# A change to a kernel

A Trainium2 kernel in raw Bass. Each change is traced through the code before it is run; then its result is given, and at the end why.

## The inputs

From the reference program:

~~~python
D_MODEL = 1024
BATCH = 1
SEQ = 256
DEPTH = 2
CTX_LEN = 256
GRID_W = 64
MLA_HEADS = 8
QK_NOPE_DIM = 64
QK_ROPE_DIM = 32
QK_HEAD_DIM = QK_NOPE_DIM + QK_ROPE_DIM
V_HEAD_DIM = 64
Q_LORA_RANK = 256
KV_LORA_RANK = 128
MLA_OUT = MLA_HEADS * V_HEAD_DIM
CONV_DIM = 512
CONV_K = 3
IN_SPLITS = [Q_LORA_RANK,
             Q_LORA_RANK + KV_LORA_RANK,
             Q_LORA_RANK + KV_LORA_RANK + QK_ROPE_DIM,
             Q_LORA_RANK + KV_LORA_RANK + QK_ROPE_DIM + CONV_DIM,
             Q_LORA_RANK + KV_LORA_RANK + QK_ROPE_DIM + 2 * CONV_DIM]
D_IN = Q_LORA_RANK + KV_LORA_RANK + QK_ROPE_DIM + 3 * CONV_DIM
KV_COL_START = Q_LORA_RANK
KV_COL_END = Q_LORA_RANK + KV_LORA_RANK + QK_ROPE_DIM
MIX_WIDTH = MLA_OUT + CONV_DIM
D_FF = 2816
N_MOD = 9
ROPE_BASE = 10000.0
EPS = 1e-6
Q_BLOCK = 128
ATTN_SCALE = 1.0 / math.sqrt(QK_HEAD_DIM)
HEAD_DIM = 64
ROPE_THETA = 10000.0
NEG_INF = -1e30
NA_HEADS = 8
NA_WIN_H = 8
NA_WIN_W = 16
DIFF_HEADS = 4
SWA_BLOCK = 128
def setup_inputs(seed=0):
    out = dict(first_inputs(seed))
    for name, value in second_inputs(seed + 1).items():
        if name != "x":
            out[name + "_2"] = value
    return out
def setup_inputs(seed=0):
    import zlib
    import numpy as np
    out = dict(_drawn_inputs(seed))
    spreads = {}
    factors = {'ctx': 3.274,
     'b_ada': 2.979,
     'q_norm_w': 8.0,
     'kv_norm_w': 8.0,
     'norm1_g_2': 5.319,
     'norm2_g_2': 4.097,
     'na_rpb_2': 8.0,
     'diff_lambda_2': 4.436,
     'diff_subln_g_2': 4.998,
     'swa_sink_2': 8.0}
    for name, (base, spread) in spreads.items():
        noise = np.random.default_rng([zlib.crc32(name.encode()), seed]).standard_normal(out[name].shape)
        drawn = base * np.exp(spread * noise) if base else spread * noise
        out[name] = __import__('jax').numpy.asarray(drawn.astype(out[name].dtype))
    for name, factor in factors.items():
        out[name] = (out[name] * factor).astype(out[name].dtype)
    return out
~~~

## The kernel

This version passes the check below. Parts that the changes do not touch are left out, as marked.

~~~python
from contextlib import ExitStack
from functools import lru_cache
import concourse.bass as bass
import numpy as np
from concourse import mybir
F32 = mybir.dt.float32
F32R = mybir.dt.float32r
U32 = mybir.dt.uint32
BF16 = mybir.dt.bfloat16
ALU = mybir.AluOpType
ACT = mybir.ActivationFunctionType
AX = mybir.AxisListType.X
P = 128
D = 1024
KC = D // P
TL, TC = 256, 256
T = TL + TC
LAT, CTX = slice(0, TL), slice(TL, T)
# ... lines 19 to 23 left out
QK, NOPE, ROPE, VD = 96, 64, 32, 64
# ... lines 25 to 36 left out
GRID = 64
NA_H, NA_W = 8, 16
HD = 64
# ... lines 40 to 42 left out
PH, NKEYS, TOPK = 8, 128, 16
# ... lines 44 to 53 left out
SUB = 8
BLOCK = 16
GROUP = 8
UP_BANKS = (0, 1, 6)
KEY_BANK, TURN_BANK = 2, 7
OUT_BANKS = 6
X_BANKS = ((0, 1), (6, 7))
WORK = 22016
# ... lines 62 to 80 left out
ORDER = {0: (3, 2, 0, 1), 1: (0, 1)}
PICKED = 3
DENSE = {0: 3 * P, 1: TL}
# ... lines 84 to 88 left out
def routing_units(l):
    tile, between, blocks = (16, 2, DENSE[0] // BLOCK) if l == 0 else (28, 4, DENSE[1] // BLOCK)
    first = tile * len(ORDER[l])
    tiles = [range(j * tile, j * tile + tile) for j in range(len(ORDER[l]))]
    gates = [range(first + b * between, first + b * between + between) for b in range(blocks)]
    return tiles, gates, range(first + blocks * between, NKEYS)
# ... lines 95 to 97 left out
def routing_panels(l):
    tiles, gates, rest = routing_units(l)
# ... lines 100 to 115 left out
def picked_places():
    tiles, gates, rest = routing_units(0)
# ... lines 118 to 121 left out
def picked_unit(place):
    kind, k, c = place
    tiles, gates, rest = routing_units(0)
# ... lines 125 to 145 left out
    before = [k for k in range(q) if row_buffer(k) == row_buffer(q)]
# ... lines 147 to 149 left out
    before = row_before(q)[0]
# ... lines 151 to 156 left out
def split_beside(l):
    tiles, gates, rest = routing_units(l)
    return [units[-1] for units in gates] if l == 1 else list(rest[1:-2:2])
# ... lines 160 to 167 left out
    before = 0 if l == 0 else NKEYS - len(split_beside(0))
# ... lines 169 to 176 left out
class Plan:
    def __init__(self):
# ... lines 179 to 203 left out
        for l, name in ((0, "even"), (1, "odd")):
# ... lines 205 to 215 left out
            for j in range(len(tiles)):
                self.key_unit[l, j] = self.use(name, f"peer_keys_{l}", 0, UNIT, 16 + keys[j] + 3)
                first = 0 if j == 0 else tiles[j - 1][keys_at(l, j - 1)] // 2
# ... lines 219 to 248 left out
class Steps:
    def __init__(self, eng, sem):
        self.eng, self.sem, self.n = eng, sem, 0
# ... lines 252 to 256 left out
    def link(self, ins):
        self.count(ins)
        self.wait()
def first_places():
    at, out = 0, []
    for first, last, width in PAIR_BLOCKS:
# ... lines 263 to 265 left out
def wait_for(eng, sem, value):
    if value > 0:
        eng.wait_ge(sem, value)
def spread(ap, axis, n):
    ap = ap.unsqueeze(axis)
    return ap.to_broadcast([n if i == axis else s for i, s in enumerate(ap.shape)])
def build(nc, d, out_dram, stop=None):
    plan = Plan()
    lay, n_params = param_layout()
    with ExitStack() as ctx:
        sb = lambda name, shape: ctx.enter_context(nc.sbuf_tensor(name, shape, F32))
        sem = lambda name: ctx.enter_context(nc.semaphore(name))
# ... lines 278 to 280 left out
        def high_low(name, shape, at, floats=0):
            return nc.alloc_sbuf_tensor_at(name, shape, F32R, offset=at + 4 * floats)
# ... lines 283 to 285 left out
        work, work_at = placed("work", [P, WORK])
        ring_low = high_low("weight_ring_low", [P, SLOTS, UNIT], ring_at)
        h_low = high_low("h_low", [P, KC, T], h_at)
# ... lines 289 to 300 left out
        ps = [ctx.enter_context(nc.psum_tensor(f"bank{b}", [P, 512], F32)) for b in range(BANKS)]
        gates_dram = nc.dram_tensor("gates", [T // BLOCK, P, NKEYS * BLOCK], F32, kind="Internal").ap()
# ... lines 303 to 362 left out
        lora_ready, conv_input, conv_ready = sem("lora_ready"), sem("conv_input"), sem("conv_ready")
        scores_done, max_ready, exp_done = sem("scores_done"), sem("max_ready"), sem("exp_done")
        probs_turned, turned_copied = sem("probs_turned"), sem("turned_copied")
        probs_joined = sem("probs_joined")
        outs_done, rows_ready = sem("outs_done"), sem("rows_ready")
        inverses_ready, pairs_scaled = sem("inverses_ready"), sem("pairs_scaled")
        inverses_turned, inverses_copied = sem("inverses_turned"), sem("inverses_copied")
# ... lines 370 to 376 stand in the diff
        gelu_ready = sem("gelu_ready")
        gelu_stored = [sem(f"gelu_stored{b}") for b in range(2)]
        gelu_loaded = [sem(f"gelu_loaded{b}") for b in range(4)]
        gate_spread, gate_copied, x_turned, final_loaded = sem("gate_spread"), sem("gate_copied"), sem("x_turned"), sem("final_loaded")
        final_added, final_weighted, final_squared, final_bias = (sem(f"final_{n}") for n in ("added", "weighted", "squared", "bias"))
        final_rooted, final_inverted, first_scaled, second_scaled = (sem(n) for n in ("final_rooted", "final_inverted", "first_scaled", "second_scaled"))
# ... lines 383 to 515 left out
        cand, cand2 = (work[:, pick_at2 + k * PH * SUMS:pick_at2 + (k + 1) * PH * SUMS].rearrange("p (h n) -> p h n", h=PH) for k in range(2))
        same = nc.alloc_sbuf_tensor_at("same", [P, PH, TOPK, TOPK], BF16, offset=work_at + 4 * pick_at2)
        keyed = nc.alloc_sbuf_tensor_at("keyed", [P, PH, TOPK, TOPK], BF16, offset=work_at + 4 * pick_at2 + 2 * PH * TOPK * TOPK)
        places = nc.alloc_sbuf_tensor_at("places", [P, 2, PH, TOPK], BF16, offset=work_at + 4 * (pick_at2 + HP * NKEYS))
# ... lines 520 to 525 left out
        routed = take(3, T)
        peer_high_at = 15744
        gelu_at = peer_high_at + KC * T
        gelu_parts = {l: work[:, gelu_at:gelu_at + 4 * t].rearrange("p (a b t) -> p a b t", a=2, b=2) for l, t in ((0, DENSE[0]), (1, T))}
        assert gelu_at + 4 * T <= WORK
        peer_h_high = high_low("peer_h_high", [P, KC, T], work_at, peer_high_at)
        query_w_high = high_low("query_w_high", [P, 2, UNIT], work_at, down_at)
# ... lines 533 to 541 stand in the diff
        gelu_far = h[:, 0:4, :].rearrange("p (a b) t -> p a b t", a=2)
        gates_size = DENSE[0] * GROUP
        gate_part = lambda at: work[:, at:at + gates_size].rearrange("p (b f k) -> p b f k", b=DENSE[0] // BLOCK, f=GROUP)
        gate_first = gate_part(0), gate_part(HP * T)
        near_at = gates_size
        gelu_nears[0] = work[:, near_at:near_at + 4 * DENSE[0]].rearrange("p (a b t) -> p a b t", a=2, b=2)
        first_low_at = near_at + 4 * DENSE[0]
        row0 = HP * T - HP * P - D
        assert first_low_at + DENSE[0] <= row0
        down_ats = {0: HP * T + gates_size, 1: down_at}
        down_highs = {l: high_low(f"down_high_{l}", [P, 2, 2, D], work_at, down_ats[l]) for l in range(2)}
        assert down_at + 4 * D <= peer_high_at
        hidden_high = high_low("hidden_high", [P, 2, 2, T], work_at, peer_high_at)
        hidden_low = high_low("hidden_low", [P, 2, 2, T], work_at, peer_high_at + 4 * T)
        first_hidden = high_low("first_hidden", [P, 4, TL], work_at, down_at + 4 * D)
        first_high = high_low("first_high", [P, DENSE[0]], work_at, down_ats[0] + 4 * D)
        first_low = high_low("first_low", [P, DENSE[0]], work_at, first_low_at)
        assert down_at + 4 * D + 4 * TL <= peer_high_at and down_ats[0] + 4 * D + DENSE[0] <= peer_high_at
# ... lines 560 to 606 left out
        def weight_unit(name, s, k):
            if name[:3] == "ffn":
                return plan.in_unit[name][k]
            first = dict(mix="in_{}", even="even_in", odd="odd_in", peer="peer_q_{}")[name.split("_")[0]]
# ... lines 611 to 742 left out
        def _(sp):
            first = lay["ident"][0]
            sp.dma_start(params[:, first:], d["params"][:, first:]).then_inc(params_loaded, 16)
            sp.dma_start(x[:, :, LAT], d["x"]).then_inc(x_loaded, 16)
# ... lines 747 to 756 left out
            def peer_loads(name, l, t):
                nt, b0, t0, p0 = t // P, at[name]["peer"], at[name]["ptile"], plan.panel0[name]
                t = DENSE[l]
                e0, blocks, stored0 = b0 * NKEYS, t // BLOCK, b0 * DENSE[0] // BLOCK
                gates, up = routing_units(l)[1], routing_panels(l)[2]
# ... lines 762 to 765 left out
                def store_gates(b):
                    sp.wait_ge(gates_copied, 4 * (stored0 + b + 1))
                    sp.dma_start(gates_dram[b], gate_tile[:, b % 2].rearrange("p f k -> p (f k)")).then_inc(gates_stored[b % 2], 16)
                def load_gelu(m):
                    sp.wait_ge(gelu_stored[m % 2], 16 * (b0 * PAIRS // 2 + m // 2 + 1))
                    dst = gelu_nears[l] if m % 4 < 2 else gelu_far
                    sp.dma_start(dst[:, m % 2, :, 0:t], gelu_dram[m, :, :, 0:t]).then_inc(gelu_loaded[m % 4], 16)
                def load_gates(g, half):
                    part = slice(half * blocks // 2, (half + 1) * blocks // 2)
                    src = gates_dram[part, :, g * GROUP * BLOCK:(g + 1) * GROUP * BLOCK].rearrange("b s k -> s b k")
                    sp.dma_start(gates_in(l, g)[:, part].rearrange("p b f k -> p b (f k)"), src).then_inc(gates_loaded[g % 2], 16)
# ... lines 777 to 781 left out
                for u in range(plan.up_unit[l, 0] + SLOTS, down0 + SLOTS):
# ... lines 783 to 787 left out
                    if u - SLOTS in pair_of:
# ... lines 789 to 795 left out
                        for half in range(2):
                            if kept == blocks and j == gates_kept + half + (1 if l == 1 else 2):
                                for b in range(2):
                                    sp.wait_ge(gates_stored[b], 16 * (stored0 + (blocks if l == 0 or half else blocks // 2)) // 2)
# ... lines 800 to 824 left out
            while u < len(plan.loads) and plan.loads[u][0] in names:
                name = plan.loads[u][0]
                if u == plan.in_unit["ffn1_0"][2]:
                    sp.dma_start(params[:, 0:first], d["params"][:, 0:first]).then_inc(tables_loaded, 16)
# ... lines 829 to 855 left out
        def _(pe):
            mm = nc.tensor.matmul
# ... lines 858 to 865 left out
            def first_products(name, s, blocks):
                r0, n0 = at[name]["rounds"], at[name]["normed"] - KC
                high, w_high = high_of(name)
# ... lines 869 to 1012 left out
            def out_product(name, t):
                b0, order, high = at[name]["parts"], parts_order(name), parts_high[name]
                p0, j0 = at[name]["pooled"], at[name]["pooled_proj"]
                def proj_ready(dc):
                    if dc < pooled_proj(name):
                        pe.wait_ge(proj_pooled, j0 + dc + 1)
                    else:
                        pe.wait_ge(proj_split, b0 - j0 + dc - pooled_proj(name) + 1)
                late = len(parts_of(name)[0][max(parts_of(name)[0])])
                def product(dc, places):
                    slot = proj_unit(name, dc) % SLOTS
                    for k in places:
# ... lines 1025 to 1027 left out
                        elif dc == 0 or k >= KC - late:
                            pe.wait_ge(parts_split, b0 - p0 + k - len(pooled_parts(name)) + 1)
# ... lines 1030 to 1045 left out
            def attention(name, beside_first_scores=lambda: None):
                jobs, dsts, subs = job_lists[name]
                n, m0, ns = 2 * len(jobs), at[name]["tile"], len(subs)
                def scores(i):
# ... lines 1050 to 1052 left out
                    mm(ps[m % 4][:, 0:j["nk"]], j["q"][q], j["k"], start=True, stop=True).then_inc(scores_done, 1)
# ... lines 1054 to 1132 left out
            def h_projections(name, s, specs, p=0):
                f0, r0 = at[name]["free"], at[name]["rounds"]
                high = high_of(name)[0]
# ... lines 1136 to 1150 left out
            def value_rows(name, s, k0, width, p, tiles, half=None, bank0=None):
                f0, r0, per = at[name]["free"], at[name]["rounds"], UNIT // width
                bank0 = p if bank0 is None else bank0
                high = high_of(name)[0]
# ... lines 1155 to 1221 left out
            def peer_stage(name, s):
# ... lines 1223 to 1226 left out
                t, b0 = DENSE[l], at[name]["peer"]
                blocks, e0, g0 = t // BLOCK, b0 * NKEYS, b0 * DENSE[0] // BLOCK
                tiles, gates, rest = routing_units(l)
                down_high = down_highs[l]
                def key_scores(j):
# ... lines 1232 to 1237 left out
                    for b in range(4):
                        for k in range(4):
                            hp = 4 * b + k
                            i = mm(ps[KEY_BANK + b][:, k * P:k * P + P], pq[:, tt, hp, :], block_of(u, hp), start=True, stop=True)
                        i.then_inc(panel_done, 1)
                def turn_h():
                    pe.wait_ge(keys_scored, 4 * (t0 + 1))
                    for k, part in enumerate((peer_h_high, h_low)):
                        for kc in range(KC):
                            i = nc.tensor.transpose(ps[KEY_BANK + 2 * k + kc // 4][:, kc % 4 * P:kc % 4 * P + P],
                                                    part[:, kc, picked_tokens].bitcast(F32), ident)
                    i.then_inc(h_turned, 1)
                def turn_picks(j, dense):
                    pe.wait_ge(picks_ready, t0 + j + 1)
                    wait_for(pe, routed_copied, r0 + dense)
                    for k in range(3):
                        i = nc.tensor.transpose(ps[TURN_BANK][:, k * P:k * P + P], picks[:, k].rearrange("p a b -> p (a b)"), ident)
                    i.then_inc(panel_done, 1)
# ... lines 1256 to 1261 stand in the diff
                        for k in range(4):
                            i = mm(ps[bank][:, k * P:k * P + P], second_mark[:, q % 2, 4 * c + k], first_mark[:, q % 2, 4 * c + k],
                                   start=True, stop=True)
                        i.then_inc(gates_done, 1)
                def up(n):
                    slot = plan.up_unit[l, n // 2] % SLOTS
                    if n in split_beside(l):
                        pe.wait_ge(up_split_dve, splits_before(l) + split_beside(l).index(n) + 1)
                    else:
                        pe.wait_ge(up_split, pool_splits(l, gates, n))
                    if n >= 3:
                        pe.wait_ge(gelu_ready, e0 + n - 2)
                    for kc in range(KC):
                        w = slice(n % 2 * D + kc * P, n % 2 * D + kc * P + P)
                        o = split_product(ps[UP_BANKS[n % 3]][:, 0:t], up_high[:, n % 3, kc * P:kc * P + P], ring_low[:, slot, w],
                                          peer_h_high[:, kc, 0:t], h_low[:, kc, 0:t], kc == 0, kc == KC - 1)
# ... lines 1278 to 1297 left out
                def rows_product(n, half, tiles=range(2)):
                    m, k, slot, high, low = down_parts(n)
# ... lines 1300 to 1304 left out
                def chunk_product(n, dc):
                    m, k, slot, high, low = down_parts(n)
# ... lines 1307 to 1358 left out
                pe.wait_ge(gates_copied, 4 * (g0 + blocks))
# ... lines 1360 to 1375 left out
        def _(act):
            A = nc.scalar.activation
            def round_unit(name, s, k):
# ... lines 1379 to 1384 left out
                A(unit_high(name, k), ring[:, u % SLOTS, :], ACT.Copy).then_inc(in_rounded, 1)
# ... lines 1386 to 1407 left out
            def norm_stage(name, s):
# ... lines 1409 to 1415 left out
                if "next" in s:
# ... lines 1417 to 1419 left out
                    high = high_of(s["next"][0])[0]
                    for kc in range(KC):
# ... lines 1422 to 1428 left out
                        A(high[:, kc, 0:t], h[:, kc, 0:t], ACT.Copy).then_inc(h_rounded, 1)
                    round_unit(*s["next"], 2)
            def ffn_stage(name, s):
                t, f0, p0 = s["t"], at[name]["ffn"] * FC, plan.panel0[name]
                o0, q0 = at[name]["ffn"] * KC, p0 + 2 * FC
                def round_out(v):
# ... lines 1435 to 1441 left out
                    A(out_part(v), ring[:, u % SLOTS, 0:FH * P], ACT.Copy).then_inc(out_rounded, 1)
                def round_chunk(f):
# ... lines 1444 to 1449 left out
                    A(ffn_high(f)[:, 0:t], ffn_hidden[:, f, 0:t], ACT.Copy).then_inc(ffn_rounded, 1)
# ... lines 1451 to 1484 left out
            def round_part(name, kc):
                w = T if name in ("mix_0", "even") else TL
                A(parts_high[name][:, kc, 0:w], h[:, kc, 0:w], ACT.Copy).then_inc(parts_rounded, 1)
            def round_proj(name, dc):
# ... lines 1489 to 1492 left out
                A(proj_weights(name, dc), ring[:, u % SLOTS, dc % 2 * D:dc % 2 * D + D], ACT.Copy).then_inc(proj_rounded, 1)
# ... lines 1494 to 1502 left out
            def attention(name):
# ... lines 1504 to 1527 left out
                def copy_inverses(p):
# ... lines 1529 to 1531 left out
                    A(rows_of(name)[:, p % 2].rearrange("p a b -> p (a b)"), ps[6 + p % 2][:, TL:2 * TL], ACT.Copy).then_inc(inverses_copied, 1)
                def copy_sub(q):
                    r = turns_before_sub(name, q)
                    act.wait_ge(probs_turned, r + 1)
                    A(subs[q], ps[4 + r % 2][:, 0:2 * P], ACT.Copy, scale=sub_gain).then_inc(turned_copied, 1)
# ... lines 1537 to 1578 left out
            def root(name, k, dst, panel, bank, cols, width):
                act.wait_ge(panel_done, plan.panel0[name] + panel + 1)
                A(dst, ps[bank][:, 0:cols], ACT.Sqrt, bias=eps[:, 0:1], scale=1.0 / width).then_inc(root_ready, 1)
            def mix_stage(name, s):
# ... lines 1583 to 1605 left out
                for tt in range(4):
                    act.wait_ge(panel_done, plan.panel0[name] + 28 + tt + 1)
                    A(mla_v[:, tt, :], ps[(28 + tt) % BANKS][:, :], ACT.Copy).then_inc(values_copied, 1)
# ... lines 1609 to 1615 left out
            def final_norm():
# ... lines 1617 to 1624 left out
                def scale_rows(tt):
# ... lines 1626 to 1628 left out
                    A(rows, rows, ACT.Copy, scale=row_scale[:, tt:tt + 1]).then_inc(first_scaled, 1)
# ... lines 1630 to 1636 left out
            def peer_stage(name, s):
                l, t, t0, p0 = s["l"], s["t"], at[name]["ptile"], plan.panel0[name]
                t, b0 = DENSE[l], at[name]["peer"]
                blocks, e0, g0 = t // BLOCK, b0 * NKEYS, b0 * DENSE[0] // BLOCK
                keys, picked, up, behind = routing_panels(l)
                tiles, gates, rest = routing_units(l)
                gelu_out, gate_tile, down_high = gelu_parts[l], gate_tiles[l], down_highs[l]
                def round_up(n):
# ... lines 1645 to 1648 left out
                    A(up_high[:, n % 3, :], ring[:, u % SLOTS, n % 2 * D:n % 2 * D + D], ACT.Copy).then_inc(up_rounded, 1)
                def gelu(n):
                    act.wait_ge(panel_done, p0 + 16 + up[n] + 1)
                    wait_for(act, gelu_stored[n // 2 % 2], 16 * (b0 * PAIRS // 2 + n // 4))
# ... lines 1653 to 1655 left out
                def copy_keys(tt):
                    for b in range(4):
                        act.wait_ge(panel_done, p0 + 16 + keys[tt] + b + 1)
                        A(sc[:, 4 * b:4 * b + 4, :].rearrange("p a b -> p (a b)"), ps[KEY_BANK + b][:, :], ACT.Copy).then_inc(keys_scored, 1)
                def copy_gates(q):
                    b = q // 2
                    if q % 2 == 0:
                        wait_for(act, gates_stored[b % 2], 16 * (g0 // 2 + b // 2))
                    for c in range(2 * (q % 2), 2 * (q % 2) + 2):
# ... lines 1665 to 1670 stand in the diff
                    round_up(n)
                def weigh_marks(q):
                    act.wait_ge(marks_ready, 2 * g0 + q + 1)
                    for k in range(SUB):
                        token = q * SUB + k
                        i = A(first_mark[:, q % 2, k, :], first_mark[:, q % 2, k, :], ACT.Copy, scale=routed[:, 2, token:token + 1])
                    i.then_inc(marks_weighted, 1)
                def copy_rows():
                    act.wait_ge(h_turned, 1)
                    for k in range(2):
                        A(picked_h[:, 4 * k:4 * k + 4, :], ps[KEY_BANK + k][:, :].rearrange("p (a b) -> p a b", a=4), ACT.Copy)\
                            .then_inc(rows_half, 1)
                copy_keys(0)
                for j, units in enumerate(tiles):
# ... lines 1685 to 1698 left out
                    A(routed[:, :, tt * P:tt * P + P], ps[TURN_BANK][:, 0:3 * P].rearrange("p (a b) -> p a b", b=P),
                      ACT.Copy).then_inc(routed_copied, 1)
                for b in range(blocks):
                    for q in range(2 * b, 2 * b + 2):
                        if l == 0 and q == 0:
                            weigh_marks(0)
                        for n in half_of(gates[b], q % 2):
# ... lines 1706 to 1712 stand in the diff
                    for b in range(2):
                        act.wait_ge(gates_stored[b], 16 * blocks // 2)
                ud, q0 = plan.unit0[f"down_{l}"], p0 + 16 + behind
                def round_pair(m):
                    u = ud + m
                    act.wait_ge(slot_full[u % SLOTS], 16 * (u // SLOTS + 1))
                    if m >= 2:
                        act.wait_ge(panel_done, q0 + m - 1)
                    for k in (1, 0):
                        A(down_high[:, m % 2, k, :], ring[:, u % SLOTS, k * D:k * D + D], ACT.Copy).then_inc(down_rounded, 1)
                def round_hidden(m, k):
                    act.wait_ge(hidden_made, e0 + 2 * m + k + 1)
                    A(hidden_parts(l, m, k)[0], gelu_in(l, m, k), ACT.Copy).then_inc(hidden_rounded, 1)
# ... lines 1726 to 1732 left out
                for m in range(1, PAIRS):
# ... lines 1734 to 1740 left out
                    if l == 1 and m == 10:
                        act.wait_ge(gate_spread, 1)
                        for k in range(2):
                            A(gate_row[:, half_cols(k)], ps[k][:, :], ACT.Copy).then_inc(gate_copied, 1)
# ... lines 1745 to 1766 left out
        def _(dve):
            V = nc.vector
            steps = Steps(dve, dve_step)
            link = steps.link
            bias_all = params[:, lay["b_ada"][0]:lay["b_ada"][0] + MODS]
            def take_rounds(name, rounds, first=0):
                for k, r in enumerate(rounds, first):
# ... lines 1774 to 1777 left out
                    V.tensor_tensor(tiles(mods[:, chunks, :]),
                                    ps[5 + m % 2][:, :].rearrange("p (c j r) -> p j c r", j=TILES, r=32)[:, :, :, 0:2],
                                    tiles(spread(bias_all[:, chunks], 2, 2)), ALU.add).then_inc(mods_ready, 1)
            def mods_stage(name, s):
# ... lines 1782 to 1785 left out
                V.tensor_tensor(h[:, 0, :], h[:, 0, :], h[:, 1, :], ALU.add).then_inc(squares_ready, KC)
# ... lines 1787 to 1797 left out
                V.scalar_tensor_tensor(gain1[:, 0, 0], m[:, 1], 1.0, spread(param("norm_w", l=2, n=3, c=KC)[:, 0, 0], 2, 2),
                                       ALU.add, ALU.mult).then_inc(gains_ready, 1)
# ... lines 1800 to 1826 left out
            def second_gains():
# ... lines 1828 to 1833 left out
                part = h[:, KC - 1, 0:2 * HD]
# ... lines 1835 to 1837 left out
                V.tensor_reduce(lam_tmp[:, 0:2], part.rearrange("p (a b) -> p a b", a=2), AX, ALU.add).then_inc(lam_sums, 1)
# ... lines 1839 to 1862 left out
            def norm_stage(name, s):
                t, tiles = s.get("t", TL), s.get("t", TL) // P
                r = ps[s["scale_bank"]][:, 0:t]
                first = s["before"] == "mods"
# ... lines 1867 to 1895 left out
            def join_squares(name, k):
                if name in norm_of and 1 <= k < KC - 1:
# ... lines 1898 to 1901 left out
                    V.tensor_tensor(total[:, 0:t], total[:, 0:t], squares_of(name, s, k)[:, 0:t], ALU.add).then_inc(squares_added, 1)
# ... lines 1903 to 1954 left out
            def split_part(name, kc):
                w = T if name in ("mix_0", "even") else TL
                dve.wait_ge(parts_rounded, at[name]["parts"] - at[name]["pooled"] + parts_order(name).index(kc) - len(pooled_parts(name)) + 1)
                V.tensor_tensor(h_low[:, kc, 0:w], h[:, kc, 0:w], parts_high[name][:, kc, 0:w].bitcast(F32), ALU.subtract)\
                    .then_inc(parts_split, 1)
            def split_proj(name, dc):
                slot, w = proj_unit(name, dc) % SLOTS, slice(dc % 2 * D, dc % 2 * D + D)
                dve.wait_ge(proj_rounded, at[name]["parts"] - at[name]["pooled_proj"] + dc - pooled_proj(name) + 1)
# ... lines 1963 to 1971 left out
            def attention(name, beside_first_scores=lambda: None):
                jobs, dsts, subs = job_lists[name]
                n, m0, ns = 2 * len(jobs), at[name]["tile"], len(subs)
                def maximum(i):
# ... lines 1976 to 1979 left out
                    if j["prep"]:
                        (kind, hd), cols = j["prep"], LAT
                        if kind == "na":
                            add = param("bias", h=NA_H, i=6, c=GRID)[:, hd, 2 - 2 * t:6 - 2 * t, :].rearrange("p i c -> p (i c)")
                        else:
                            add, cols = param("band", a=2, b=P)[:, t], slice((1 - t) * P, (2 - t) * P)
# ... lines 1986 to 1992 left out
                def join_probs(i):
                    m, nk = m0 + i, jobs[step_at(i)[0]]["nk"]
                    k, first, second = m % 8, probs[:, (m - 1) % 4, 0:nk], probs[:, m % 4, 0:nk]
# ... lines 1996 to 1999 left out
                    V.scalar_tensor_tensor(first, second, factor, first, ALU.mult, ALU.add).then_inc(probs_joined, 1)
# ... lines 2001 to 2066 left out
            def mix_stage(name, s):
# ... lines 2068 to 2070 left out
                for p, (dst, cols) in enumerate(((mla_cq[:, 0], t), (mla_cq[:, 1], t), (mla_ckv, T))):
                    arrived(name, p)
                    V.tensor_copy(dst[:, 0:cols], ps[p][:, 0:cols]).then_inc(bank_free, 1)
# ... lines 2074 to 2078 left out
                V.tensor_tensor(mla_kpe[pe_rows, LAT], a[pe_rows], b[pe_rows], ALU.add).then_inc(bank_free, 1)
# ... lines 2080 to 2126 left out
            def rotated_chunks(name, s, p, dst, chunks, ctx_too, scale=1.0):
                last = 9 if name == "even" else 5
                for c in range(chunks):
# ... lines 2130 to 2133 left out
                    V.tensor_tensor(dst[:, c, LAT], a, b, ALU.add).then_inc(bank_free, 1)
# ... lines 2135 to 2138 left out
            def copied_panels(name, p, dsts, s=None, shift=0):
                for k, dst in enumerate(dsts):
# ... lines 2141 to 2144 left out
                    V.tensor_copy(dst, src).then_inc(bank_free, 1)
# ... lines 2146 to 2174 left out
            def final_norm(last_panel):
                def add_rows(tt, half):
                    rows, cols = sum_rows[:, tt, half_cols(half)], half_cols(half)
                    link(V.tensor_tensor(rows, ps[2 + 2 * tt + half][:, :], gate_row[:, cols], ALU.mult))
                    V.tensor_tensor(rows, rows, ps[X_BANKS[tt][half]][:, :], ALU.add).then_inc(final_added, 1)
# ... lines 2180 to 2199 left out
                V.tensor_scalar(row_bias, row_squares[:, 0:2], 1.0 / D, EPS, ALU.mult, ALU.add).then_inc(final_bias, 1)
# ... lines 2201 to 2204 left out
            def peer_stage(name, s):
# ... lines 2206 to 2214 left out
                b0, e0, r0 = at[name]["peer"], at[name]["peer"] * NKEYS, at[name]["rtile"]
                blocks, g0 = DENSE[l] // BLOCK, b0 * DENSE[0] // BLOCK
                gates, behind = routing_units(l)[1], routing_panels(l)[3]
# ... lines 2218 to 2235 left out
                def make_rows():
                    dve.wait_ge(rows_half, 2)
                    for k in range(2):
                        part = picked_h[:, 4 * k:4 * k + 4, :]
                        i = V.tensor_tensor(part, part, ps[KEY_BANK + 2 + k][:, :].rearrange("p (a b) -> p a b", a=4), ALU.add)
                    i.then_inc(rows_made, 1)
                def subtract(dst, src, high):
                    return V.tensor_tensor(dst, src, high.bitcast(F32), ALU.subtract)
                for j, tt in enumerate(ORDER[l]):
# ... lines 2245 to 2288 left out
                    V.tensor_tensor(soft, f16, f16[:, :, 0:1].to_broadcast([P, PH, TOPK]), ALU.subtract).then_inc(softmax_in, 1)
# ... lines 2290 to 2297 left out
                    for m in range(2):
                        link(V.tensor_tensor(same[:, :, :, :], spread(places[:, m], 2, TOPK), spread(pick_table[:, m], 1, PH), ALU.is_equal))
                        beside_routing()
                        link(V.tensor_tensor(keyed[:, :, :, :], same[:, :, :, :], spread(idx[:, :, m, :], 3, TOPK), ALU.mult))
                        if m == 0 and j - (l == 0) > 0:
                            dve.wait_ge(routed_copied, r0 + j - (l == 0))
                        link(V.tensor_reduce(picks[:, m], keyed.rearrange("p h a k -> p h k a"), AX, ALU.add))
                    beside_routing()
                    dve.wait_ge(softmax_out, t0 + j + 1)
                    link(V.tensor_reduce(soft_sum, soft, AX, ALU.add))
                    link(V.reciprocal(soft_inv, soft_sum))
                    if dense:
                        V.tensor_tensor(picks[:, 2], soft, spread(soft_inv, 2, TOPK), ALU.mult).then_inc(picks_ready, 1)
                        continue
                    first_key, second_key = (picks[:, m].rearrange("p a b -> p (a b)") for m in range(2))
                    link(V.scalar_tensor_tensor(pick_at_f, first_key, float(NKEYS), second_key, ALU.mult, ALU.add))
                    V.tensor_copy(pick_index, pick_at_f).then_inc(index_ready, 1)
                    V.tensor_tensor(pick_gates.rearrange("p (a b) -> p a b", a=PH), soft, spread(soft_inv, 2, TOPK), ALU.mult).then_inc(picks_ready, 1)
                dve.wait_ge(routed_copied, r0 + DENSE[l] // P)
                def marks(q):
# ... lines 2318 to 2341 stand in the diff
                ud, q0 = plan.unit0[f"down_{l}"], p0 + 16 + behind
                def weigh(m):
                    for k in range(2):
                        n = 2 * m + k
                        g = n // GROUP
                        if n % GROUP == 0:
                            dve.wait_ge(gates_loaded[g % 2], 32 * (b0 * (NKEYS // GROUP // 2) + g // 2 + 1))
                        if k == 0:
                            dve.wait_ge(gelu_loaded[m % 4], 16 * (b0 * (PAIRS // 4) + m // 4 + 1))
                        hidden = gelu_in(l, m, k).rearrange("p (b c) -> p b c", c=BLOCK)
                        V.tensor_tensor(hidden, hidden, gates_in(l, g)[:, :, n % GROUP, :], ALU.mult).then_inc(hidden_made, 1)
                def split_hidden(m, k):
                    dve.wait_ge(hidden_rounded, e0 + 2 * m + k + 1)
                    high, low = hidden_parts(l, m, k)
                    subtract(low, gelu_in(l, m, k), high).then_inc(hidden_ready, 1)
                def split_down(m):
                    slot = (ud + m) % SLOTS
                    dve.wait_ge(down_rounded, e0 + 2 * m + 2)
                    subtract(ring_low[:, slot, 0:D], ring[:, slot, 0:D], down_highs[l][:, m % 2, 0, :]).then_inc(down_split_dve, 1)
# ... lines 2361 to 2405 left out
        def _(pool):
            G = nc.gpsimd
            steps = Steps(pool, pool_step)
            def mix_stage(name, s):
# ... lines 2410 to 2419 left out
                for k, src, dst in ((0, dict(b=-1), dict(a=1)), (2, dict(a=1), dict(b=-1))):
                    for c, n in segments:
                        part = conv_part[:, 0:TL - 1]
# ... lines 2423 to 2429 left out
            def mixer_stage(name, s):
                ns, b0, j0 = len(job_lists[name][2]), at[name]["pooled"], at[name]["pooled_proj"]
                pairs, w = parts_of(name)[0], T if name == "even" else TL
                def make_proj(dc):
# ... lines 2434 to 2436 left out
                    high = proj_weights(name, dc)
                    G.tensor_copy(high, ring[:, slot, cols]).then_inc(proj_begun, 1)
                    pool.wait_ge(proj_begun, j0 + dc + 1)
                    G.tensor_tensor(ring_low[:, slot, cols], ring[:, slot, cols], high.bitcast(F32), ALU.subtract).then_inc(proj_pooled, 1)
                def make_part(kc):
                    k, high = parts_order(name).index(kc), parts_high[name][:, kc, 0:w]
                    G.tensor_copy(high, h[:, kc, 0:w]).then_inc(parts_begun, 1)
                    pool.wait_ge(parts_begun, b0 + k + 1)
                    G.tensor_tensor(h_low[:, kc, 0:w], h[:, kc, 0:w], high.bitcast(F32), ALU.subtract).then_inc(parts_pooled, 1)
# ... lines 2446 to 2460 left out
            def peer_stage(name, s):
                l, b0 = s["l"], at[name]["peer"]
                e0 = b0 * NKEYS
                def gather(q):
                    before, n = row_before(q)
                    pool.wait_ge(index_ready, 1)
                    if before is not None:
                        pool.wait_ge(picked_done, before + 1)
                    elif row_buffer(q) > 2 * ROW_BUFFERS:
                        for b in range(2):
                            pool.wait_ge(gates_stored[b], 16 * (DENSE[0] // BLOCK) // 2)
                    k, rows = q % SLOT_PICKS, d["up_rows"] if q < SLOT_PICKS else d["down_rows"]
# ... lines 2473 to 2478 stand in the diff
                        w = slice(n % 2 * D, n % 2 * D + D)
# ... lines 2480 to 2485 stand in the diff
                ud = plan.unit0[f"down_{l}"]
                for m in range(PAIRS):
                    slot = (ud + m) % SLOTS
                    pool.wait_ge(down_rounded, e0 + 2 * m + 1)
                    G.tensor_tensor(ring_low[:, slot, D:], ring[:, slot, D:], down_highs[l][:, m % 2, 1, :].bitcast(F32), ALU.subtract)\
                        .then_inc(down_split, 1)
# ... lines 2492 to 2496 left out
                if l == 0:
                    after, norm = norm_of[name]
                    total = squares_of(after, norm, 0)
                    for k in range(1, POOLED + 1):
# ... lines 2501 to 2503 left out
                        G.tensor_tensor(total, total, squares_of(after, norm, k), ALU.add).then_inc(squares_pooled, 1)
            none = lambda name, s: None
            G.memset(ones[:, :], 1.0).then_inc(ones_ready, 1)
# ... lines 2507 to 2523 left out
def lay_out(a):
# ... lines 2525 to 2530 left out
    def tokens(v):
# ... lines 2532 to 2540 left out
    every = np.concatenate([w[l].T for w in (a["w_ada"], a["w_mod_2"]) for l in range(2)])
    d["mod_w"] = every[P * PER_ROUND * len(EARLY):].reshape(-1, 2, P, D).transpose(0, 2, 1, 3).reshape(-1, P, UNIT)
    n_kv = QRANK + KVRANK
    for l in range(2):
# ... lines 2545 to 2552 left out
        low = n_kv - NOPE + np.arange(P)
# ... lines 2554 to 2592 left out
    part = {}
# ... lines 2594 to 2636 left out
~~~

## The check

Each version is built for the chip and then run in the instruction-level simulator with its race detector on. The run must end, and the outputs must be finite and agree with the reference within bounds. A version can fail by a data race, a semaphore race, a deadlock, NaN or inf, wrong values, a read of memory that it has not written, or a refusal by the build. The simulator fills memory that was never written with NaN and refuses most reads of bytes that still belong to an earlier tile.

## Change 1, to the kernel above

~~~diff
--- before.py
+++ after.py
@@ -370,7 +370,8 @@
         sub_squared, sub_rooted, sub_scaled = sem("sub_squared"), sem("sub_rooted"), sem("sub_scaled")
         keys_scored, keys_read, picks_ready = sem("keys_scored"), sem("keys_read"), sem("picks_ready")
         softmax_in, softmax_out, routed_copied = sem("softmax_in"), sem("softmax_out"), sem("routed_copied")
-        marks_ready, marks_weighted = sem("marks_ready"), sem("marks_weighted")
+        marks_ready, marks_weighted, marks_high = sem("marks_ready"), sem("marks_weighted"), sem("marks_high")
+        gates_begun, gates_parted = sem("gates_begun"), sem("gates_parted")
         gates_done, gates_copied = sem("gates_done"), sem("gates_copied")
         gates_stored = [sem(f"gates_stored{b}") for b in range(2)]
         gates_loaded = [sem(f"gates_loaded{b}") for b in range(2)]
@@ -533,9 +534,17 @@
         up_high = high_low("up_high", [P, 3, D], params_at, lay["bias"][0])
         take = scratch()
         first_mark, second_mark = take(2, SUB, P), take(2, SUB, P)
+        mark_rows = high_low("mark_rows", [P, 2, SUB, P], work_at, 2 * SUB * P)
+        gate_high, gate_low = work[:, 0:TL], ps[TURN_BANK][:, 0:TL]
+        mark_pairs = [part[:, :, TL:T].rearrange("p t (a k) -> p t a k", a=2) for part in (peer_h_high, h_low)]
+        assert SUB == KC and TL == 2 * P
         gate_tiles = {1: take(2, NKEYS, BLOCK)}
         at8 = lambda n: work[:, HP * T:HP * T + n]
         gate_tiles[0] = at8(2 * NKEYS * BLOCK).rearrange("p (a b c) -> p a b c", a=2, b=NKEYS)
+        def half_gates(q, e):
+            k0 = q % 2 * SUB + 2 * e
+            parts = ps[KEY_BANK + e][:, :].rearrange("p (t a k) -> p a k t", a=2, k=P)
+            return gate_tiles[1][:, q // 2 % 2, :, k0:k0 + 2], (parts[:, 0], parts[:, 1])
         take = scratch()
         gate_rest = take(2, T // BLOCK, GROUP, BLOCK)
         gelu_nears = {1: take(2, 2, T)}
@@ -1256,6 +1265,14 @@
                 def gate_half(q):
                     b = q // 2
                     pe.wait_ge(marks_weighted, 2 * g0 + q + 1)
+                    if l == 1:
+                        for c in range(2):
+                            wait_for(pe, gates_copied, 4 * g0 + 2 * (q - 1) + c + 1)
+                            for k in range(4 * c, 4 * c + 4):
+                                i = mm(ps[KEY_BANK + k // 2][:, k % 2 * TL:k % 2 * TL + TL], mark_rows[:, q % 2, k],
+                                       mark_pairs[q % 2][:, k].rearrange("p a k -> p (a k)"), start=True, stop=True)
+                            i.then_inc(gates_done, 1)
+                        return
                     for c in range(2):
                         bank = KEY_BANK + 2 * (q % 2) + c
                         wait_for(pe, gates_copied, 4 * (g0 + b - 1) + 2 * (q % 2) + c + 1)
@@ -1665,6 +1682,15 @@
                         act.wait_ge(gates_done, 4 * (g0 + b) + c + 1)
                         A(gate_tile[:, b % 2, :, 4 * c:4 * c + 4], ps[KEY_BANK + c][:, :].rearrange("p (t k) -> p k t", k=P),
                           ACT.Copy).then_inc(gates_copied, 1)
+                def begin_gates(q):
+                    if q % 2 == 0:
+                        wait_for(act, gates_stored[q // 2 % 2], 16 * (g0 // 2 + q // 4))
+                    for c in range(2):
+                        act.wait_ge(gates_done, 4 * g0 + 2 * q + c + 1)
+                        for e in range(2):
+                            dst, (high, low) = half_gates(q, 2 * c + e)
+                            i = A(dst, high, ACT.Copy)
+                        i.then_inc(gates_begun, 1)
                 for k in range(3, 8):
                     round_unit(name, s, k)
                 for n in range(3):
@@ -1706,7 +1732,10 @@
                             gelu(n)
                         if l == 0 and q + 1 < 2 * blocks:
                             weigh_marks(q + 1)
-                        copy_gates(q)
+                        if l == 0:
+                            copy_gates(q)
+                        else:
+                            begin_gates(q)
                 for n in rest[:-2]:
                     gelu(n)
                 if l == 0:
@@ -2318,24 +2347,49 @@
                     wait_for(dve, gates_done, 4 * g0 + 2 * (q - 1))
                     tokens = slice(q * SUB, q * SUB + SUB)
                     every = spread(turn_iota, 1, SUB)
-                    V.tensor_tensor(second_mark[:, q % 2], every, spread(routed[:, 1, tokens], 2, P), ALU.is_equal)
-                    first = first_mark[:, q % 2]
+                    V.tensor_tensor((second_mark if l == 0 else mark_rows)[:, q % 2], every, spread(routed[:, 1, tokens], 2, P), ALU.is_equal)
+                    first = first_mark[:, q % 2] if l == 0 else mark_pairs[q % 2][:, :, 1]
                     V.tensor_tensor(first, every, spread(routed[:, 0, tokens], 2, P), ALU.is_equal).then_inc(marks_ready, 1)
-                    if l == 0:
-                        return
-                    dve.wait_ge(marks_ready, 2 * g0 + q + 1)
-                    V.tensor_tensor(first, first, spread(routed[:, 2, tokens], 2, P), ALU.mult).then_inc(marks_weighted, 1)
+                def part_gates():
+                    rounded = high_low("gate_rounded", [P, TL], work_at)
+                    link(V.tensor_copy(rounded[:, :], routed[:, 2, LAT]))
+                    subtract(gate_low, routed[:, 2, LAT], rounded[:, :]).then_inc(gates_parted, 1)
+                def low_marks(q):
+                    dve.wait_ge(gates_parted, 1)
+                    dve.wait_ge(marks_high, q + 1)
+                    low = mark_pairs[q % 2][:, :, 1]
+                    V.tensor_tensor(low, low.bitcast(F32), spread(gate_low[:, q * SUB:q * SUB + SUB], 2, P), ALU.mult).then_inc(marks_weighted, 1)
+                def join_gates(q):
+                    for c in range(2):
+                        dve.wait_ge(gates_begun, 2 * q + c + 1)
+                        for e in range(2):
+                            dst, (high, low) = half_gates(q, 2 * c + e)
+                            o = V.tensor_tensor(dst, dst, low, ALU.add)
+                        o.then_inc(gates_copied, 1)
                 def split_up(n):
                     slot = plan.up_unit[l, n // 2] % SLOTS
                     w = slice(n % 2 * D, n % 2 * D + D)
                     dve.wait_ge(up_rounded, e0 + n + 1)
                     subtract(ring_low[:, slot, w], ring[:, slot, w], up_high[:, n % 3, :]).then_inc(up_split_dve, 1)
+                if l == 1:
+                    part_gates()
                 marks(0)
+                if l == 1:
+                    marks(1)
+                    low_marks(0)
+                    split_up(split_beside(l)[0])
+                    low_marks(1)
                 for q in range(2 * blocks):
-                    if q + 1 < 2 * blocks:
+                    if l == 0 and q + 1 < 2 * blocks:
                         marks(q + 1)
-                    if l == 1 and q % 2 == 0:
-                        split_up(split_beside(l)[q // 2])
+                    if l == 1:
+                        if q + 2 < 2 * blocks:
+                            marks(q + 2)
+                        join_gates(q)
+                        if q % 2 and q + 1 < 2 * blocks:
+                            split_up(split_beside(l)[(q + 1) // 2])
+                        if q + 2 < 2 * blocks:
+                            low_marks(q + 2)
                     if l == 0:
                         for c in range(1 + q % 2):
                             picked_product(picked_at["half", q, c])
@@ -2473,6 +2527,15 @@
                     G.indirect_dma_start(picked_row(q), None, rows, bass.IndirectOffsetOnAxis(ap=pick_index[:, k:k + 1], axis=0))\
                         .then_inc(rows_gathered[row_buffer(q)], 16)
                 beside = split_beside(l)
+                gates = routing_units(l)[1]
+                mark_behind = {gates[q // 2][2 * (q % 2) + (q == 0)]: q for q in range(2 * len(gates))} if l == 1 else {}
+                def high_marks(q):
+                    g0 = b0 * DENSE[0] // BLOCK
+                    pool.wait_ge(marks_ready, 2 * g0 + q + 1)
+                    pool.wait_ge(gates_parted, 1)
+                    pair = mark_pairs[q % 2]
+                    G.tensor_tensor(pair[:, :, 0], pair[:, :, 1].bitcast(F32), spread(gate_high[:, q * SUB:q * SUB + SUB], 2, P), ALU.mult)\
+                        .then_inc(marks_high, 1)
                 for n in range(NKEYS):
                     if n not in beside:
                         slot = plan.up_unit[l, n // 2] % SLOTS
@@ -2480,6 +2543,8 @@
                         pool.wait_ge(up_rounded, e0 + n + 1)
                         G.tensor_tensor(ring_low[:, slot, w], ring[:, slot, w], up_high[:, n % 3, :].bitcast(F32), ALU.subtract)\
                             .then_inc(up_split, 1)
+                    if n in mark_behind:
+                        high_marks(mark_behind[n])
                     for q in range(SLOT_PICKS):
                         if l == 0 and gathered_behind(q) == n:
                             gather(q)
~~~

### Trace

**Step 1. Hunks.**
- Semaphores: `marks_high`, `gates_begun`, `gates_parted` are added.
- Buffers: `mark_rows` (F32R, `work` floats 2048 to 4095), `gate_high` (`work` 0 to 255), `gate_low` (bank 7, columns 0 to 255), `mark_pairs` (columns 256 to 511 of `peer_h_high` and `h_low`), and the helper `half_gates` over banks 2 to 5.
- PE `gate_half`: for l == 1, eight matmuls of 256 columns over banks 2 to 5.
- ACT: `begin_gates` copies the high half and counts `gates_begun`; it replaces `copy_gates` for l == 1.
- DVE: `part_gates`, `low_marks`, `join_gates`; `split_up` moves; `marks` runs two ahead; `gates_copied` now comes from DVE for l == 1, as `marks_weighted` still does.
- Pool: `high_marks(q)` behind chosen units n.

**Step 2. Shapes and arithmetic.** `part[:, :, TL:T]` is [128, 8, 256], viewed as [128, 8, 2, 128]; k and a fold to 256 contiguous columns. A product is lhsT [128, 128] F32R by rhs [128, 256] F32R into `ps[2 + k // 2][:, k % 2 * 256:+256]`, so two tokens fill 512 fp32, one bank. Both use `start=True` in one bank; nothing accumulates, and the Trainium skill's PSUM page says only bits are cleared, not data. `half_gates` reads bank e as (t a k), giving `parts[:, 0]` of [128, 128 keys, 2 tokens]. The destination columns are `q % 2 * 8 + 2 * e`, and bank e holds tokens 2e and 2e+1. For q = 1, e = 3 that is columns 14 and 15. High plus low times a 0/1 mark gives back the gate, so values agree.

**Step 3. Operand rules.** Pool touches only SBUF: `pair`, and `gate_high` in `work`. The low gates in PSUM are read by DVE alone, one PSUM input beside an SBUF one, as the PSUM page requires. `join_gates` has `dst` in SBUF and `low` in PSUM, also one. The DVE write of `gate_low` is fp32. F32R operands of the matmul are all written under F32R names: `mark_rows` by `is_equal`, slot 0 by Pool, slot 1 by `low_marks`.

**Step 4. Is `gate_high` written before Pool reads it?** `gate_rounded` sits at `work_at`, the bytes of `work[:, 0:TL]`. `link(V.tensor_copy(...))` waits for it, then `subtract(gate_low, ...).then_inc(gates_parted, 1)`. Pool does `pool.wait_ge(gates_parted, 1)`. The old `first_mark` had those bytes, but l == 1 no longer writes it. Bank 7 was last filled by `turn_picks`; DVE has passed `routed_copied, r0 + DENSE[l] // P`, so ACT has read it. `UP_BANKS` are 0, 1, 6, so no PE write meets bank 7 here.

**Step 5. Are the mark slots free?** With t = 256, `up` reads only columns 0:t of `peer_h_high` and `h_low`, so 256 to 511 are not operands of l == 1. `gelu_far` lies in `h`, and its loads take `0:t`. `hidden_high` overlays `peer_high_at`, but its inputs need loaded gates, hence every `gates_copied`. Other left-out users of those columns cannot be seen.

**Step 6. Mark ordering, counts.** g0 = 24. Before the loop: `marks(0)` waits `gates_done` 94, `marks(1)` 96; l == 0 ends at 96. `marks(2)` in iteration 0 waits 96 + 2 = 98, the products of q = 0, before slot 0 is rewritten. `marks(17)` in iteration 15 waits 128, products 0 to 15. The last is `marks(31)` in iteration 29, at 156. Pool reads slot a = 1 after `marks_ready` 48 + q + 1 and writes a = 0. DVE overwrites a = 1 only after `marks_high` q + 1. That wait also covers DVE's own read-after-write, since Pool waited for the marks' completion. PE waits `marks_weighted` 48 + q + 1, which follows both halves.

**Step 7. Banks 2 to 5 among three engines.** For q, c, PE waits `gates_copied` 96 + 2(q−1) + c + 1: 95 and 96 at q = 0, 97 and 98 at q = 1. ACT waits `gates_done` 96 + 2q + c + 1 and reads banks 2 + 2c, 3 + 2c. DVE waits `gates_begun` 2q + c + 1, then reads the same pair. Each pair passes PE, ACT, DVE, PE; the other pair is in different banks. The key scores held there reached `sc` before the picks that fed the marks. No collision is possible.

**Step 8. Gate tile and store.** ACT waits `gates_stored[b % 2]` before the first write of block b. DVE adds in place after `gates_begun`. SP's `store_gates(b)` waits 4(24 + b + 1), which is now four DVE counts per block. ACT's 96 counts precede the first DVE count, so no wait can be met by a mixture. Loads into low `work` come under `kept == blocks`; the last store's wait follows all joins if `kept` counts issued stores, though its update is left out.

**Step 9. Can Pool, DVE, PE and ACT close a cycle?** Gate units of l == 1 are 56 + 4b to 59 + 4b; DVE splits 59 + 4b. Pool's marks stand behind n = 57, 58, 60, 62, ..., 118. The rounding of a unit three ahead appears to follow each `gelu`; its line is left out.
- First trips: `low_marks(0)` needs Pool past 57, then `split_up(59)`, which needs `gelu(56)` and so `up(56)`; both are free of gates.
- q = 1: `join_gates(1)`, then `split_up(63)`, needs `gelu(60)`, which follows `begin_gates(1)` on ACT and needs `up(60)`, whose split Pool does before `high_marks(2)`. `low_marks(2)` was done in iteration 0.
- Middle, q = 15: `split_up(91)` needs `gelu(88)`; Pool splits 88 before `high_marks(16)`. `low_marks(17)` comes after, and PE needs it only for product 17.
- Last: `split_up` index 15 at q = 29; q = 31 only joins.

Nothing needs a Pool split beyond the mark Pool is blocked on. PE's interleaving is left out, but either order of `up` and `gate_half` inside one q holds.

**Step 10. Does SP's store block a load?** Joining block b needs `low_marks(2b + 2)`, behind unit 60 + 4b. That is pair 30 + 2b, just past the block's own pairs 28 + 2b and 29 + 2b. Loads run `SLOTS` units ahead, so it should be issued before the store; the store's place is in left-out lines.

**Step 11. Weighing.** No printed line gives a fault. The riskiest access is the in-place `low_marks` over the marks Pool reads and PE consumes, closed by `dve.wait_ge(marks_high, q + 1)`. Remaining doubt: an unseen user of the upper halves of `h` or `work`, and SP's order. The forecast is a pass.

Verdict before the run: it passes the check (chance of passing: 84 in 100).

### Result

The version read memory that it had not written, or went out of bounds.

~~~text
RuntimeError: Attempt to read data for sbuf tensor work (id: 9) accessed memory that's potentially conflicting with
  - gate_rounded_39950 (line 282, 
~~~

## Trying a fix

The message, cut after "(line 282,", refuses a read through `work` (id 9) of bytes held by `gate_rounded_39950`; line 282 is the `return` of `high_low`, where that tensor is allocated. `part_gates` writes the rounded gates as `rounded`, 256 floats at `work_at`. Pool's `high_marks` then reads `gate_high[:, q * SUB:q * SUB + SUB]`, and the change set `gate_high` to `work[:, 0:TL]`: the same bytes under another tensor. Step 4 showed that `gates_parted` orders write before read, so the name is at fault, not the time. A repair can write and read one F32R tensor, seen as F32 by Pool. Writing through `work` as F32 would lose the F32R rounding, so `gate_high` itself becomes that tensor. `mark_rows`, `mark_pairs` and `gate_low` are already written and read under one tensor each.

~~~diff
--- before.py
+++ after.py
@@ -536,5 +536,5 @@
         first_mark, second_mark = take(2, SUB, P), take(2, SUB, P)
         mark_rows = high_low("mark_rows", [P, 2, SUB, P], work_at, 2 * SUB * P)
-        gate_high, gate_low = work[:, 0:TL], ps[TURN_BANK][:, 0:TL]
+        gate_high, gate_low = high_low("gate_rounded", [P, TL], work_at), ps[TURN_BANK][:, 0:TL]
         mark_pairs = [part[:, :, TL:T].rearrange("p t (a k) -> p t a k", a=2) for part in (peer_h_high, h_low)]
         assert SUB == KC and TL == 2 * P
@@ -2352,7 +2352,6 @@
                     V.tensor_tensor(first, every, spread(routed[:, 0, tokens], 2, P), ALU.is_equal).then_inc(marks_ready, 1)
                 def part_gates():
-                    rounded = high_low("gate_rounded", [P, TL], work_at)
-                    link(V.tensor_copy(rounded[:, :], routed[:, 2, LAT]))
-                    subtract(gate_low, routed[:, 2, LAT], rounded[:, :]).then_inc(gates_parted, 1)
+                    link(V.tensor_copy(gate_high[:, :], routed[:, 2, LAT]))
+                    subtract(gate_low, routed[:, 2, LAT], gate_high[:, :]).then_inc(gates_parted, 1)
                 def low_marks(q):
                     dve.wait_ge(gates_parted, 1)
@@ -2535,5 +2534,5 @@
                     pool.wait_ge(gates_parted, 1)
                     pair = mark_pairs[q % 2]
-                    G.tensor_tensor(pair[:, :, 0], pair[:, :, 1].bitcast(F32), spread(gate_high[:, q * SUB:q * SUB + SUB], 2, P), ALU.mult)\
+                    G.tensor_tensor(pair[:, :, 0], pair[:, :, 1].bitcast(F32), spread(gate_high[:, q * SUB:q * SUB + SUB].bitcast(F32), 2, P), ALU.mult)\
                         .then_inc(marks_high, 1)
                 for n in range(NKEYS):
~~~

The DVE copy, the DVE subtraction and Pool's product now use one tensor, so the read through `work` that the check refused is gone. Address, size, rounding and every semaphore count stay as they were. The bitcast keeps four bytes per element, as in the printed `up_high` subtraction. The first fault stopped the run early in the new path, so a race over the upper columns of `h_low` or in left-out lines may still be hidden; a pass is likelier. Chance of passing: 81 in 100.

The patched version passed the check.

The run confirms that the refused reads were Pool's reads of `gate_high` through `work`; the patched version was not run on a chip. Bytes, arithmetic, waits and counts stay the same, so the patch quiets a check on allocations and alters nothing that the program computes. It gives up no part of the change and no overlap. The printed code shows no second place to mend.

## Why change 1 failed

The rule comes from the check's text and the message: most reads are refused where the bytes were last written under a different allocation, even at equal addresses, and order does not help. Before the change these bytes served as `first_mark`, a view of `work` written and read under that one name.

A chip would not be harmed by this: it sees one address, and the code makes Pool wait on the semaphore chain that begins after the write's completion (`link`, then `gates_parted`). The write is a VectorE instruction, and the Trainium skill's PSUM page says that engine-attached semaphore updates fire on instruction completion. Only the checker objects. No chip run is shown.

The trace in hindsight. Step 4 went wrong. It asked "Is `gate_high` written before Pool reads it?", noted that "`gate_rounded` sits at `work_at`, the bytes of `work[:, 0:TL]`", and closed on `gates_parted`. It assumed that equal bytes plus a semaphore suffice, and never asked under which name the bytes were written. The same change shows the accepted form: `pair[:, :, 1].bitcast(F32)` reads the F32R tensor through its own allocation.

Step 3 passed the same place by: it listed "`gate_high` in `work`" and checked only the memory and engine of the operand. Step 11 then said that no printed line gives a fault, which was false, and named `low_marks` as the riskiest access, although from `marks` to the product its mark bytes keep one allocation.

The recounted semaphore values, 94 to 156 for `marks` and 95 to 98 on PE, agree with the code, taking b0 as 1 for the second layer. The trace named no second fault, and the patched version showed none.

To carry over. When a change places a new tensor over an existing scratch buffer, follow each read of those bytes back to its last write and check that both go through the same allocation; a semaphore orders them but does not satisfy this check.
